# A change to a kernel

A Trainium2 kernel in raw Bass. Each change is traced through the code before it is run; then its result is given, and at the end why.

## The inputs

From the reference program:

~~~python
D_MODEL = 2048
BATCH = 1
SEQ = 256
DEPTH = 1
DEC_BATCH = 8
DEC_SEQ = 16
PAST_LEN = 128
CHUNK = 64
Q_BLOCK = 128
SPARSE_Q_BLOCK = CHUNK
MLA_HEADS = D_MODEL // 256
MLA_NOPE = 128
MLA_ROPE = 64
MLA_V = 128
KV_LORA = 512
DSA_HEADS = D_MODEL // 256
DSA_HEAD_DIM = 128
IDX_HEADS = 16
IDX_DIM = 64
TOPK_MAX = 256
N_BUCKETS = 32
MAX_DISTANCE = 128
ROPE_THETA = 10000.0
EPS = 1e-6
WIDTH_A = MLA_HEADS * MLA_V
WIDTH_B = DSA_HEADS * DSA_HEAD_DIM
MIX_WIDTH = WIDTH_A + WIDTH_B
IN_SPLITS = (MLA_HEADS * (MLA_NOPE + MLA_ROPE), KV_LORA, MLA_ROPE, WIDTH_A,
             WIDTH_B, WIDTH_B, WIDTH_B, IDX_HEADS * IDX_DIM, IDX_DIM, IDX_HEADS, WIDTH_B)
IN_WIDTH = sum(IN_SPLITS)
kernel_name = "hybrid_mla_dsa_streaming_step"
_drawn_inputs = setup_inputs
def setup_inputs(seed: int = 0) -> dict:
    key = jax.random.key(seed)
    ks = jax.random.split(key, 24)
    nrm = lambda k, shape, s=1.0: jax.random.normal(k, shape, jnp.float32) * s
    return {
        "x_prompt": nrm(ks[0], (BATCH, SEQ, D_MODEL)),
        "x_sample": nrm(ks[1], (DEC_BATCH, DEC_SEQ, D_MODEL)),
        "cache_mla_ckv": nrm(ks[2], (DEPTH, DEC_BATCH, PAST_LEN, KV_LORA)),
        "cache_mla_krope": nrm(ks[3], (DEPTH, DEC_BATCH, PAST_LEN, MLA_ROPE)),
        "cache_dsa_k": nrm(ks[4], (DEPTH, DEC_BATCH, PAST_LEN, DSA_HEADS, DSA_HEAD_DIM)),
        "cache_dsa_v": nrm(ks[5], (DEPTH, DEC_BATCH, PAST_LEN, DSA_HEADS, DSA_HEAD_DIM)),
        "cache_idx_k": nrm(ks[6], (DEPTH, DEC_BATCH, PAST_LEN, IDX_DIM)),
        "c_prompt": nrm(ks[7], (BATCH, D_MODEL)),
        "c_sample": nrm(ks[8], (DEC_BATCH, D_MODEL)),
        "w_ada": nrm(ks[9], (DEPTH, D_MODEL, 3 * D_MODEL), 0.5 * D_MODEL ** -0.5),
        "b_ada": nrm(ks[10], (DEPTH, 3 * D_MODEL), 0.02),
        "ln_gain": 1.0 + nrm(ks[11], (DEPTH, D_MODEL), 0.02),
        "w_in": nrm(ks[12], (DEPTH, D_MODEL, IN_WIDTH), D_MODEL ** -0.5),
        "mla_kv_gain": 1.0 + nrm(ks[13], (DEPTH, KV_LORA), 0.02),
        "w_uk": nrm(ks[14], (DEPTH, MLA_HEADS, MLA_NOPE, KV_LORA), KV_LORA ** -0.5),
        "w_uv": nrm(ks[15], (DEPTH, MLA_HEADS, MLA_V, KV_LORA), KV_LORA ** -0.5),
        "rel_bias": nrm(ks[16], (N_BUCKETS, DSA_HEADS), 0.5),
        "out_gain_a": 1.0 + nrm(ks[17], (DEPTH, WIDTH_A), 0.02),
        "out_gain_b": 1.0 + nrm(ks[18], (DEPTH, WIDTH_B), 0.02),
        "w_out": nrm(ks[19], (DEPTH, MIX_WIDTH, D_MODEL), MIX_WIDTH ** -0.5),
        "final_gain": 1.0 + nrm(ks[20], (D_MODEL,), 0.02),
    }
def setup_inputs(seed=0):
    import zlib
    import numpy as np
    out = dict(_drawn_inputs(seed))
    spreads = {}
    factors = {'mla_kv_gain': 7.98,
     'out_gain_a': 156.158,
     'out_gain_b': 162.162,
     'final_gain': 23.331,
     'cache_mla_ckv': 8.0,
     'cache_mla_krope': 8.0}
    for name, (base, spread) in spreads.items():
        noise = np.random.default_rng([zlib.crc32(name.encode()), seed]).standard_normal(out[name].shape)
        drawn = base * np.exp(spread * noise) if base else spread * noise
        out[name] = __import__('jax').numpy.asarray(drawn.astype(out[name].dtype))
    for name, factor in factors.items():
        out[name] = (out[name] * factor).astype(out[name].dtype)
    return out
~~~

## The kernel

This version passes the check below. Parts that the changes do not touch are left out, as marked.

~~~python
from contextlib import ExitStack
import numpy as np
import concourse.bass as bass
from concourse import mybir
F32 = mybir.dt.float32
F32R = mybir.dt.float32r
ALU = mybir.AluOpType
ACT = mybir.ActivationFunctionType
AX = mybir.AxisListType
P = 128
D = 2048
KT = D // P
NT = 3
TOK = NT * P
SEQ, DB, DS, PAST = 256, 8, 16, 128
HEADS, HD, ROPE, LORA = 8, 128, 64, 512
# ... lines 17 to 28 left out
IDX_SCALE = float(IE) ** -0.5 * float(IH) ** -0.5
# ... lines 30 to 77 stand in the diff
    "st": "T", "ss": "S", "sp": "S", "so": "O", "oa": "O", "ysq": "O",
# ... lines 79 to 81 left out
ROUNDS = [(2, 0, 3), (2, 3, 2)] + [(1, 3 * n, 3) for n in range(2)] + [(1, 6, 2)]
ROUNDS += [(0, 3 * n, 3) for n in range(2)] + [(0, 6, 2)]
def plan():
    rows = [[] for _ in UNITS]
    def put(u, *steps):
        rows[u] += steps
    def run(u, kind, n, stride=1):
        for i in range(n):
# ... lines 90 to 112 stand in the diff
    u = LAST_UNIT["misc", 0] + 1
# ... lines 114 to 129 left out
        for kind, lag in (("mp", 0), ("mt", 1), ("mv", 2)):
            if 0 <= h - lag < HEADS:
                put(u + h, (kind, h - lag))
    put(u, ("ld_krc", 0))
# ... lines 134 to 144 stand in the diff
        for kind, lag in (("sp", 1), ("st", -1), ("so", 2), ("ss", 0)):
# ... lines 146 to 156 left out
    run(u, "ysq", 8)
# ... lines 158 to 166 stand in the diff
            put(u + i, ("iacc", i - 1))
# ... lines 168 to 174 left out
    put(u - 7, ("ld_k", 0), ("ld_k", 1))
# ... lines 176 to 185 stand in the diff
                put(u + n, (kind, n - lag))
        if 2 <= n + 2 < DB:
# ... lines 188 to 216 stand in the diff
    count, table = {"S": 0, "T": 0, "O": 0}, {}
    for row in PLAN:
        for kind, i in row:
# ... lines 220 to 228 left out
    per = 2 if n < 8 else 4
# ... lines 230 to 238 left out
    eye = np.eye(P, dtype=np.float32)
# ... lines 240 to 271 left out
def program(nc, i, o, ctx):
    base = -(-nc.sbuf_base // 64) * 64
    end = base
    def fixed(name, shape, dt=F32):
        nonlocal end
        t = nc.alloc_sbuf_tensor_at(name, shape, dt, offset=end)
        end += -(-4 * int(np.prod(shape[1:])) // 64) * 64
# ... lines 279 to 287 stand in the diff
    rep = fixed("rep", [P, DB, P])
# ... lines 289 to 293 left out
    modT = fixed("modT", [P, 2, KT, 9])
    gcol = fixed("gcol", [P, 32])
# ... lines 296 to 299 left out
    stat = fixed("stat", [P, 64])
    ssq_y = fixed("ssq_y", [P, NT, 4])
    u0 = end
    def at(name, kib, shape, dt=F32):
        off = u0 + int(kib * 1024)
        assert off + 4 * int(np.prod(shape[1:])) <= 229344, name
        return nc.alloc_sbuf_tensor_at(name, shape, dt, offset=off)
    wuvT = at("wuvT", 0, [P, CB, HEADS * HD])
# ... lines 308 to 321 stand in the diff
    qrr = at("qrr", 52, [P, NT, HEADS, ROPE])
# ... lines 323 to 340 left out
    stage = at("stage", 76, [P, NT, 512])
# ... lines 342 to 357 left out
    rl = at("rl", 58, [P, 512])
# ... lines 359 to 365 stand in the diff
    vp = at("vp", 28, [P, 2, HEADS * HD])
# ... lines 367 to 370 left out
    qbd = at("qbd", 58, [P, HEADS, P])
    modG = [at("modG0", 12, [P, D // 2]), at("modG1", 58, [P, D // 2])]
    res = at("res", 28, [P, NT, D])
# ... lines 374 to 384 stand in the diff
        if name not in sems:
            sems[name] = ctx.enter_context(nc.semaphore(name))
        return sems[name]
    raw_loaded = [sem(f"raw_loaded{n}") for n in range(RAW)]
    hi_ready, lo_ready, unit_used = sem("hi_ready"), sem("lo_ready"), sem("unit_used")
    proj_free = [sem(f"proj_free{n}") for n in range(NPB)]
    full = {b: sem(f"bank_{b}_full") for b in "STO"}
    free = {b: sem(f"bank_{b}_free") for b in "STO"}
    w_in = i["w_in"][0].rearrange("(k p) n -> p k n", p=P)
# ... lines 394 to 400 stand in the diff
    def unit_sources(kind, j, k0, k1):
        ks = slice(k0, k1)
        if kind == "ada":
            return [(0, 512, w_ada[:, ks, j * 512:(j + 1) * 512])]
        if kind == "wo":
            return [(0, 512, w_out[:, ks, j * 512:(j + 1) * 512])]
        if kind == "misc":
            return [(0, 64, w_in[:, ks, KR0:KR0 + 64]), (64, 80, w_in[:, ks, KI0:KI0 + 80])]
        if kind == "qr":
# ... lines 410 to 416 stand in the diff
    landed = [16 * sum(parts[v] for v in range(u % RAW, u + 1, RAW)) for u in range(len(UNITS))]
    x_rows = [i["x_prompt"][0].rearrange("(t p) d -> p t d", p=P), i["x_sample"].rearrange("b t d -> (b t) d")]
    out_rows = {
# ... lines 420 to 424 left out
        "vb": (o["v_p"][0, 0].rearrange("(t p) h d -> p t (h d)", p=P), o["v_s"][0].rearrange("b t h d -> (b t) (h d)")),
# ... lines 426 to 432 stand in the diff
    def emptied(eng, kind, n, b=None):
        b = b or STEP_BANKS[kind][-1]
        eng.wait_ge(free[b], USES[kind, n, b] + 1)
    def moved(eng, kind, j):
# ... lines 437 to 461 stand in the diff
            for name, cols in (("y_lo", slice(0, D // 2)), ("y_hi", slice(D // 2, D))):
                sp.wait_ge(sem(name), t + 1)
                sp.dma_start(rows[:, cols], res[:, t, cols]).then_inc(sem("y_out"), 16)
        sp.wait_ge(sem("y_out"), 16 * 2 * NT)
    @block.gpsimd
    def _(pool):
        pool.memset(ones[:], 1.0).then_inc(sem("ones_set"), 1)
# ... lines 469 to 474 stand in the diff
# ... lines 475 to 499 left out
        def rk(_):
# ... lines 501 to 507 left out
            for j in range(HEADS):
                load(wcol[DS * j:DS * (j + 1), :, :],
# ... lines 510 to 517 stand in the diff
            load(wuv[:, h % 2, :], i["w_uv"][0, h], f"wuv_in{h % 2}")
# ... lines 519 to 544 left out
# ... lines 545 to 576 stand in the diff
                filled(pool, "dso", b - 1)
            load(vc[:], i["cache_dsa_v"][0, b].rearrange("s h d -> s (h d)"), "vc_in")
            load(vnew[0:DS, :], o["v_s"][0, b].rearrange("t h d -> t (h d)"), "vnew_in")
        def ld_res(_):
# ... lines 581 to 606 stand in the diff
    def _(act):
        chain = sem("act_chain")
        links = [0]
        def link(ins):
            links[0] += 1
            ins.then_inc(chain, 1)
            act.wait_ge(chain, links[0])
        def copy(out, in_, scale=1.0, func=ACT.Copy, **kw):
            return nc.scalar.activation(out, in_, func, scale=scale, **kw)
        def split(u):
# ... lines 617 to 619 left out
            if u >= SPLIT:
                act.wait_ge(unit_used, u - SPLIT + 1)
            w = per * unit_cols(kind)
            copy(w_hi[:, u % SPLIT, 0:w], raw[:, u % RAW, 0:w]).then_inc(hi_ready, 1)
        def evict(c, u):
            kind, j, per, nb = CHUNKS[c][:4]
# ... lines 626 to 650 stand in the diff
                    ins = copy(misc[:, n, :], src[:, 0:144])
# ... lines 652 to 674 left out
                    act.wait_ge(sem("xsq"), 2 * t + g)
                nc.scalar.activation(sqx[:], x_sb[:, t, g * 1024:(g + 1) * 1024], ACT.Square,
                                     accum_out=stat[:, 2 * t + g:2 * t + g + 1]).then_inc(sem("xsq"), 1)
# ... lines 678 to 720 left out
        def expo(kind, nth, e, n_parts, src=None):
# ... lines 722 to 763 left out
        def ysq(n):
# ... lines 765 to 772 left out
            nc.scalar.activation(osq[:, n % 2, :], src[:, n % 8, :], ACT.Square).then_inc(sem("osq_ready"), 1)
            if n % 8 == 7:
                filled(act, "ysq", n, "O")
# ... lines 776 to 783 stand in the diff
            act.wait_ge(sem("y_done"), n + 1)
            src = o_aT if n < 8 else o_bT
            copy(hT_hi[:, n, :], src[:, n % 8, :]).then_inc(sem("hT_hi_ready"), 1)
# ... lines 787 to 805 left out
        def ks(b):
# ... lines 807 to 809 left out
            copy(kcT[:, 0:4, 0:P], bank["T"][:].rearrange("p (h s) -> p h s", s=P)).then_inc(free["T"], 1)
        def gbc(n):
            filled(act, "gbc", n, "T")
            copy(gateB[:, n % 2, 512 * (n // 2):512 * (n // 2 + 1)], bank["T"][:]).then_inc(free["T"], 1)
        steps = {"gains": gains, "bias": bias, "xsq": xsq, "xr": xr, "xT": xT, "h": h, "ckn": ckn, "ckT": ckT, "kiT": kiT_,
                 "qrT": qrT_, "qrsT": qrsT_, "vm": vm_, "mp": mp, "mt": mt, "krc": krc_, "st": st, "ss": ss, "sp": sp,
# ... lines 816 to 831 stand in the diff
# ... lines 832 to 848 left out
    def _(dve):
        chain = sem("dve_chain")
        links = [0]
        def link(ins):
            links[0] += 1
            ins.then_inc(chain, 1)
            dve.wait_ge(chain, links[0])
        V = nc.vector
        def split(u):
            c, k = UNITS[u]
# ... lines 859 to 865 stand in the diff
            sums = stat[:, 0:6].rearrange("p (t g) -> p t g", g=2)
            link(V.tensor_reduce(stat[:, 8:11], sums, AX.X, ALU.add))
            V.tensor_scalar(stat[:, 8:11], stat[:, 8:11], 1.0 / D, EPS, ALU.mult, ALU.add).then_inc(sem("xms"), 1)
# ... lines 869 to 875 stand in the diff
            V.tensor_copy(wuvT[:, :, HD * h_:HD * (h_ + 1)],
# ... lines 877 to 892 stand in the diff
            link(V.tensor_tensor(smp, smp, modT[:, 1, kt, 1:9].unsqueeze(2).broadcast_to([P, DB, DS]), ALU.mult))
            V.tensor_tensor(smp, smp, modT[:, 0, kt, 1:9].unsqueeze(2).broadcast_to([P, DB, DS]),
                            ALU.add).then_inc(sem("h_ready"), 1)
            dve.wait_ge(sem("hT_hi_ready"), kt + 1)
            V.tensor_tensor(hT_lo[:, kt, :], xsT[:, kt, :], hT_hi[:, kt, :].bitcast(F32),
                            ALU.subtract).then_inc(sem("hT_ready"), 1)
# ... lines 899 to 907 left out
        def rotate(out, src, cos, sin, w):
# ... lines 909 to 919 left out
# ... lines 920 to 926 stand in the diff
            V.tensor_copy(kid[:, :, 1, :], misc[:, :, 64:128])
            V.tensor_scalar(wis[:], misc[:, :, 128:144], IDX_SCALE, None, ALU.mult).then_inc(sem("rk_ready"), 1)
# ... lines 929 to 943 left out
                ins = V.tensor_tensor_reduce(probs[:, e, p0:p0 + w], bank["S"][:, p0:p0 + w], mask(p0, w), 1.0,
                                             -BIG, ALU.add, ALU.max, stat[:, 40 + 2 * e + s0:41 + 2 * e + s0])
# ... lines 946 to 982 left out
            V.tensor_reduce(stat[:, 32 + 2 * e:33 + 2 * e], bank["S"][:, 0:NKEY], AX.X, ALU.max,
                            negate=True).then_inc(sem(kind + "_max"), 1)
# ... lines 985 to 1003 left out
        def y(n):
            src = o_aT if n < 8 else o_bT
            blk = src[:, n % 8, :]
# ... lines 1007 to 1013 stand in the diff
            V.tensor_tensor(hT_lo[:, n, :], src[:, n % 8, :], hT_hi[:, n, :].bitcast(F32),
                            ALU.subtract).then_inc(sem("hT_ready"), 1)
# ... lines 1016 to 1082 left out
                 "tk": tk, "kl": kl, "ks": ks, "dso": dso}
# ... lines 1084 to 1095 stand in the diff
            if u + LEAD < len(UNITS):
# ... lines 1097 to 1099 left out
                    steps[name](n)
# ... lines 1101 to 1118 stand in the diff
                                    ALU.mult).then_inc(proj_free[b], 1)
# ... lines 1120 to 1125 stand in the diff
                        link(V.tensor_reduce(stat[:, 52 + t:53 + t], ssq_y[:, t, :], AX.X, ALU.add))
                        V.tensor_scalar(stat[:, 52 + t:53 + t], stat[:, 52 + t:53 + t], 1.0 / D, EPS, ALU.mult,
                                        ALU.add).then_inc(sem("fms"), 1)
# ... lines 1129 to 1137 left out
    def _(pe):
        mm, tr = nc.tensor.matmul, nc.tensor.transpose
        def take(kind, n, b):
            if USES[kind, n, b]:
                pe.wait_ge(free[b], USES[kind, n, b])
# ... lines 1143 to 1156 stand in the diff
                    for m, w in enumerate((hi_, lo_)):
                        ins = mm(banks[0][0:66, :], cs[:, per * k + n, :], w[:, n, :], start=first and n == m == 0,
# ... lines 1159 to 1171 stand in the diff
            else:
                for blk in range(2):
                    cols = slice(P * blk, P * (blk + 1))
# ... lines 1175 to 1187 left out
        def xT(n):
            t, g = n % NT, n // NT
# ... lines 1190 to 1196 stand in the diff
            out = take("uvT", h_, "S")
            for q in range(CB):
                ins = tr(out[:, P * q:P * (q + 1)], wuv[:, h_ % 2, P * q:P * (q + 1)], eye[:])
# ... lines 1200 to 1212 stand in the diff
# ... lines 1213 to 1432 left out
        def dso(b):
# ... lines 1434 to 1437 left out
            for h_ in range(HEADS):
                cols, q = slice(HD * h_, HD * (h_ + 1)), slice(DS * h_, DS * (h_ + 1))
                mm(out[:, q], vc[:, cols], probsT[:, b % 2, q], start=True, stop=False)
                ins = mm(out[:, q], vnew[0:DS, cols], probsT[0:DS, b % 2, P + DS * h_:P + DS * (h_ + 1)],
# ... lines 1442 to 1450 stand in the diff
        steps = {"gains": gains, "bias": bias, "xT": xT, "uvT": uvT, "modT": modT_, "ckT": ckT, "kiT": kiT_, "qrT": qrT_,
                 "qrsT": qrsT_, "ukT": ukT, "kn": kn, "vm": vm_, "mp": mp, "mt": mt, "mv": mv, "ql": ql, "krc": krc_,
                 "st": st, "ss": ss, "sp": sp, "so": so, "oa": oa, "ysq": ysq, "kic": kic_, "ip": ip, "is": is_,
# ... lines 1454 to 1463 stand in the diff
# ... lines 1464 to 1480 left out
    arrays, ins, outs = {}, {}, {}
    for name in _INS:
        arrays[f"in_{name}"] = _np.ascontiguousarray(inputs[name])
        ins[name] = None
    for name, a in constants().items():
        arrays[f"in_{name}"] = _np.ascontiguousarray(a)
        ins[name] = None
    for name in ins:
        a = arrays[f"in_{name}"]
        ins[name] = nc.dram_tensor(f"in_{name}", a.shape, mybir.dt.from_np(a.dtype), kind="ExternalInput").ap()
# ... lines 1491 to 1495 left out
~~~

## The check

Each version is built for the chip and then run in the instruction-level simulator with its race detector on. The run must end, and the outputs must be finite and agree with the reference within bounds. A version can fail by a data race, a semaphore race, a deadlock, NaN or inf, wrong values, a read of memory that it has not written, or a refusal by the build. The simulator fills memory that was never written with NaN and refuses most reads of bytes that still belong to an earlier tile.

## Change 1, to the kernel above

~~~diff
--- before.py
+++ after.py
@@ -30,48 +30,69 @@
 NDELTA = 2 * SEQ
 QA0, CKV0, KR0, GA0 = 0, 1536, 2048, 2112
 QB0, KB0, VB0, QI0, KI0, WI0, GB0 = 3136, 4160, 5184, 6208, 7232, 7296, 7312
-RAW, SPLIT = 4, 3
+RAW, SPLIT = 6, 4
 LEAD = SPLIT - 1
 UCOL = 1024
 NPB = 5
-HALF = KT // 2
+GL = 4
+MQ = 4
 def chunks():
-    out = [("ada", c, 2, 1, 0, KT) for c in (0, 1, 4, 5, 2)] + [("kbh", 0, 2, NT, 0, HALF)]
-    out += [("ada", 3, 2, 1, 0, KT), ("ada", 6, 2, 1, 0, KT)] + [("kbh", 1, 2, NT, 0, HALF)]
-    out += [("ada", 7, 2, 1, 0, KT)]
-    out += [("kb", j, 2, NT, HALF, KT) for j in range(2)]
-    out += [("ckv", 0, 2, NT, 0, KT), ("misc", 0, 4, NT, 0, KT), ("qr", 0, 2, NT, 0, KT)]
-    out += [("qn", j, 4, 2, 0, KT) for j in range(4)]
-    out += [("vb", j, 2, NT, 0, KT) for j in range(2)]
-    for kind in ("ga", "qi", "qb", "gb"):
-        out += [(kind, j, 4, 2, 0, KT) for j in range(4)]
-    out += [("ada", c, 2, 1, 0, KT) for c in range(8, 12)]
-    out += [("wo", c, 2, NT, 0, KT) for c in range(4)]
+    out = [("ada", c, 2, 1) for c in (0, 4)] + [("kb", 0, 2, NT)] + [("ada", c, 2, 1) for c in (1, 5, 2, 6, 3, 7)]
+    out += [("ga", 0, 4, 2), ("ckv", 0, 2, NT), ("misc", 0, 4, NT), ("qr", 0, 2, NT)]
+    out += [("qn", j, 4, 2) for j in range(4)]
+    out += [("kb", 1, 2, NT)] + [("vb", j, 2, NT) for j in range(2)]
+    out += [("ga", j, 4, 2) for j in range(1, 4)]
+    for kind in ("qi", "qb", "gb"):
+        out += [(kind, j, 4, 2) for j in range(4)]
+    out += [("ada", c, 2, 1) for c in range(8, 12)]
+    out += [("wo", c, 2, NT) for c in range(4)]
     return out
 CHUNKS = chunks()
+CHUNK_OF = {ch[:2]: c for c, ch in enumerate(CHUNKS)}
+TAIL = 3
 def units():
-    count = [(ch[5] - ch[4]) // ch[2] for ch in CHUNKS]
-    rest = [[(c, k) for k in range(count[c])] for c in range(len(CHUNKS))]
-    by_kind = {ch[:2]: c for c, ch in enumerate(CHUNKS)}
-    out = [u for c in range(4) for u in rest[c]]
-    ada = [u for j in (2, 3, 6, 7) for u in rest[by_kind["ada", j]]]
-    keys = [u for j in range(2) for u in rest[by_kind["kbh", j]]]
-    out += ada[:ADA_AHEAD]
-    for n, u in enumerate(keys):
-        out += [u] + ada[ADA_AHEAD + 3 * n:ADA_AHEAD + 3 * n + 3]
-    out += ada[ADA_AHEAD + 3 * len(keys):]
-    return out + [u for c in range(by_kind["kb", 0], len(CHUNKS)) for u in rest[c]]
-ADA_AHEAD = 6
+    def of(kind, j):
+        c = CHUNK_OF[kind, j]
+        return [(c, k) for k in range(KT // CHUNKS[c][2])]
+    keys, gates = of("kb", 0), of("ga", 0)
+    out = of("ada", 0) + of("ada", 4)
+    for q in range(1, 4):
+        ada = of("ada", q) + of("ada", 4 + q)
+        out += ada[:6] + [keys[2 * q - 2]] + ada[6:11] + [keys[2 * q - 1]] + ada[11:]
+    out += gates[:3] + keys[6:] + gates[3:]
+    ga1, ada8 = CHUNK_OF["ga", 1], CHUNK_OF["ada", 8]
+    for c in range(CHUNK_OF["ckv", 0], ga1):
+        out += of(*CHUNKS[c][:2])
+    dense = [u for c in range(ga1, ada8) for u in of(*CHUNKS[c][:2])]
+    ada = [u for c in range(8, 12) for u in of("ada", c)]
+    for n, u in enumerate(dense):
+        out.append(u)
+        if n % 2 and len(ada) > TAIL:
+            out.append(ada.pop(0))
+    out += ada
+    for c in range(4):
+        out += of("wo", c)
+    return out
 UNITS = units()
 FIRST_UNIT = {ch[:2]: UNITS.index((c, 0)) for c, ch in enumerate(CHUNKS)}
-LAST_UNIT = {ch[:2]: UNITS.index((c, (ch[5] - ch[4]) // ch[2] - 1)) for c, ch in enumerate(CHUNKS)}
-CHUNK_OF = {ch[:2]: c for c, ch in enumerate(CHUNKS)}
-BANKS, BEFORE = [], []
-for _ch in CHUNKS:
-    _at = sum(len(x) for x in BANKS)
-    _mine = [(_at + _n) % NPB for _n in range(_ch[3])]
-    BEFORE.append([sum(x.count(_b) for x in BANKS) for _b in _mine])
-    BANKS.append(_mine)
+LAST_UNIT = {ch[:2]: UNITS.index((c, KT // ch[2] - 1)) for c, ch in enumerate(CHUNKS)}
+def banks():
+    out, before, ring = [], [], 0
+    for kind, j, _, nb in CHUNKS:
+        if kind == "ada":
+            mine = [3 + "041526378".index(str(j)) % 2 if j < 8 else 4]
+        elif (kind, j) == ("ga", 0):
+            mine = [3, 4]
+        elif nb == 2:
+            mine = [0, 1] if out[-1][0] == 2 else [2, 3]
+        else:
+            mine = [(ring + n) % NPB for n in range(nb)]
+            if kind != "kb" or j:
+                ring += nb
+        before.append([sum(x.count(b) for x in out) for b in mine])
+        out.append(mine)
+    return out, before
+BANKS, BEFORE = banks()
 STEP_BANKS = {
     "gains": "S", "bias": "O", "xT": "T", "uvT": "S", "modT": "S", "ckT": "T", "kiT": "S", "qrT": "T", "qrsT": "TO",
     "ukT": "T", "kn": "O", "vm": "O", "mp": "S", "mt": "T", "mv": "O", "ql": "O", "krc": "T",
@@ -90,23 +111,23 @@
             rows[u + stride * i].append((kind, i))
     put(0, ("ld_x", 0))
     put(1, ("ld_small", 0))
-    put(6, ("gains", 0))
-    put(7, ("bias", 0))
-    run(9, "xsq", NT)
-    put(12, ("xr", 0))
-    run(13, "xT", 12)
-    run(18, "ld_uv", 8, 2)
-    run(26, "uvT", 8, 2)
-    u = FIRST_UNIT["ada", 2] - 1
-    put(u, ("modT", 0), ("h", 0), ("h", 1))
-    run(u + 1, "h", 0)
-    for n in range(2, HALF):
-        put(u + n, ("h", n))
-    u = LAST_UNIT["ada", 7]
-    put(u, ("modT", 1), ("h", 8), ("h", 9), ("h", 10))
-    for n in range(11, KT):
-        put(u + (n - 9) // 2, ("h", n))
-    put(u + 6, ("bias_rd", 0))
+    run(4, "xsq", NT)
+    put(7, ("xr", 0))
+    run(8, "xT", NT)
+    put(12, ("gains", 0))
+    put(13, ("bias", 0))
+    for g in range(1, 4):
+        for t in range(NT):
+            put(14 + 5 * g + t, ("xT", NT * g + t))
+    for q in range(4):
+        u = LAST_UNIT["ada", MQ + q]
+        put(u, ("modT", q))
+        for n in range(MQ):
+            put(u + 1 + (n if q < 3 else n // 2), ("h", MQ * q + n))
+    put(40, ("bias_rd", 0))
+    for n in range(HEADS):
+        put(52 + 3 * n, ("ld_uv", n))
+        put(54 + 3 * n, ("uvT", n))
     u = LAST_UNIT["ckv", 0] + 1
     put(u, ("ckn", 0))
     run(u + 1, "ckT", NT)
@@ -134,11 +155,10 @@
     for n in range(HEADS):
         put(u + HEADS + n // 2, ("ld_uk", HEADS + n))
     u += HEADS + 2
-    for n in range(HEADS):
-        put(u + n // 2, ("ql", n))
+    run(u, "ql", HEADS)
     run(u, "krc", 2)
-    u += HEADS // 2
-    put(u, ("ld_ck", 0), ("ld_ck", 1), ("ld_ck", 2))
+    u += HEADS
+    put(u - 1, ("ld_ck", 0), ("ld_ck", 1), ("ld_ck", 2))
     put(u + 1, ("st", 0))
     u += 2
     for n in range(DB + 2):
@@ -158,9 +178,9 @@
     run(u + 6, "kic", 2)
     u = max(u + 8, LAST_UNIT["ga", 3] + 2)
     for i in range(8):
-        put(u + i - 1, ("ld_g", i))
+        put(max(u + i - 3, u - 1), ("ld_g", i))
         put(u + i, ("y", i))
-    assert u + 8 < LAST_UNIT["qi", 3]
+    assert u + 8 < FIRST_UNIT["qb", 0]
     u = LAST_UNIT["qi", 3] + 1
     for i in range(9):
         if i:
@@ -176,10 +196,10 @@
     put(u + 1, ("kl", 0))
     put(u + 2, ("kl", 1), ("ld_k", 2))
     put(u + 4, ("kl", 2))
-    u += len(ROUNDS)
+    u = max(u + len(ROUNDS), LAST_UNIT["qb", 3] + 1)
     put(u - 1, ("ld_kc", 0))
     put(u, ("ks", 0), ("ld_kc", 1))
-    u = max(u + 1, LAST_UNIT["qb", 3] + 1)
+    u += 1
     for n in range(DB + 2):
         for kind, lag in (("dsp", 1), ("dso", 2), ("ds", 0), ("ks", -1)):
             if 0 <= n - lag < DB and (kind, n - lag) != ("ks", 0):
@@ -188,29 +208,31 @@
             put(u + n, ("ld_kc", n + 2))
         if n < DB:
             put(u + n, ("ld_vc", n))
-    u += DB + 2
-    put(u, ("ld_v", 0))
+    u += DB
+    put(u + 2, ("ld_v", 0))
     for h in range(HEADS + 2):
         for kind, lag in (("dp", 0), ("dt", 1), ("dv", 2)):
             if 0 <= h - lag < HEADS:
                 put(u + h, (kind, h - lag))
     u += HEADS + 2
     put(u + 1, ("ld_res", 0))
-    w0 = FIRST_UNIT["wo", 0]
-    y0 = LAST_UNIT["gb", 3] + 2
-    for i in range(8):
-        put(y0 + i, ("yh", i))
-    put(u, ("ld_g", 8), ("ld_g", 9))
     for i in range(8):
         put(u + 1 + i // 2, ("ysq", 8 + i))
     for i in range(8):
-        if i >= 2:
-            put(u + 4 + i, ("ld_g", 8 + i))
-        put(u + 5 + i, ("y", 8 + i), ("yh", 8 + i))
-    assert u + 13 < w0
-    for i in range(6):
-        put(w0 - 4 + i // 2, ("gbc", i))
-    put(w0 - 1, ("gbc", 6), ("gbc", 7))
+        v = max(u + 5 + i // 2, LAST_UNIT["gb", i // 2] + (6 if i >= 6 else 2))
+        put(v - 2 - (i >= 6), ("ld_g", 8 + i))
+        put(v, ("y", 8 + i))
+    w0 = FIRST_UNIT["wo", 0]
+    assert v < w0 + 5
+    for i in range(4):
+        put(LAST_UNIT["gb", 3] + 1, ("yh", i))
+    for i in range(4, KT):
+        put(w0 + i // 2 - 2, ("yh", i))
+    for j in range(4):
+        put(u + 1 if j < 3 else w0, ("ld_gate", j))
+    put(w0, ("ld_fgain", 0))
+    for i in range(8):
+        put(u + 5 + i if i < 6 else w0 + i - 3, ("gbc", i))
     return rows
 PLAN = plan()
 def uses():
@@ -279,9 +301,10 @@
         return t
     hT_hi = fixed("hT_hi", [P, KT, TOK], F32R)
     hT_lo = fixed("hT_lo", [P, KT, TOK], F32R)
+    raw_at = end
     raw = fixed("raw", [P, RAW, UCOL])
+    w_lo = nc.alloc_sbuf_tensor_at("w_lo", [P, RAW, UCOL], F32R, offset=raw_at)
     w_hi = fixed("w_hi", [P, SPLIT, UCOL], F32R)
-    w_lo = fixed("w_lo", [P, SPLIT, UCOL], F32R)
     cs = fixed("cs", [P, KT, 66], F32R)
     eye = fixed("eye", [P, P])
     rev = fixed("rev", [P, 2, P])
@@ -308,14 +331,14 @@
     x_sb = at("x_sb", 16, [P, NT, D])
     xsT = at("xsT", 40, [P, KT, TOK])
     modA = at("modA", 64, [P, 2 * D])
-    c_sb = at("c_sb", 80, [P, D])
-    part = at("part", 16, [P, 2, NT, 512])
-    cT = at("cT", 56, [P, KT, 9])
+    c_rows = at("c_rows", 80, [P, 2, P])
+    xdiag = at("xdiag", 82, [P, NT, P])
+    cT = at("cT", 56, [P, 9, KT])
     gains_in = at("gains_in", 88, [P, P])
     relb = at("relb", 88.5, [P, HEADS])
     onehot = at("onehot", 89, [P, NDELTA])
     biasv = at("biasv", 91, [P, NDELTA])
-    wuv = at("wuv", 80, [P, 2, LORA])
+    wuv = at("wuv", 24, [P, 2, LORA])
     kvg = at("kvg", 84, [P, LORA])
     ckvn = at("ckvn", 46, [P, NT, LORA])
     misc = at("misc", 68, [P, NT, 144])
@@ -359,7 +382,7 @@
     rls = at("rls", 60, [P, 2, NKEY])
     osq = at("osq", 62, [P, 2, TOK])
     rstd_y = at("rstd_y", 65, [P, TOK])
-    gl = at("gl", 66.5, [P, 2, TOK])
+    gl = at("gl", 66.5, [P, GL, TOK])
     q_bT = at("q_bT", 46, [P, HEADS, TOK])
     kT = at("kT", 0, [P, HEADS, TOK])
     kload = at("kload", 62, [P, 2, HEADS * HD])
@@ -374,11 +397,12 @@
     gateB = at("gateB", 0, [P, 2, D])
     fgain = at("fgain", 70, [P, D])
     gtmp = at("gtmp", 52, [P, NT, 512])
-    sqf = at("sqf", 78, [P, 512])
+    sqf = at("sqf", 62, [P, 512])
     ps = [nc.alloc_psum_tensor(f"proj{n}", [P, 512], F32) for n in range(NPB)]
     bank = {n: nc.alloc_psum_tensor(f"bank{n}", [P, 512], F32) for n in "STO"}
     bias_d = nc.dram_tensor("bias_scratch", [HEADS, NDELTA], F32).ap()
     wi_d = nc.dram_tensor("wi_scratch", [P, IH], F32).ap()
+    gate_d = nc.dram_tensor("ada_gate_scratch", [18, D], F32).ap()
     g_d = nc.dram_tensor("gate_scratch", [16, P, TOK], F32).ap()
     sems = {}
     def sem(name):
@@ -394,7 +418,7 @@
     w_ada = i["w_ada"][0].rearrange("(k p) n -> p k n", p=P)
     w_out = i["w_out"][0].rearrange("(k p) n -> p k n", p=P)
     def unit_cols(kind):
-        return 144 if kind == "misc" else 512 if kind in ("ada", "ckv", "qr", "kbh", "kb", "vb", "wo") else 256
+        return 144 if kind == "misc" else 512 if kind in ("ada", "ckv", "qr", "kb", "vb", "wo") else 256
     def unit_view(t, slot, kind, per):
         n = unit_cols(kind)
         return t[:, slot, 0:per * n].rearrange("p (k n) -> p k n", n=n)
@@ -410,7 +434,7 @@
             return None
         if kind == "qn":
             return [(n * P, P, w_in[:, ks, QA0 + 192 * (2 * j + n):QA0 + 192 * (2 * j + n) + P]) for n in range(2)]
-        c0, w = {"ckv": (CKV0, 512), "kbh": (KB0, 512), "kb": (KB0, 512), "vb": (VB0, 512), "ga": (GA0, 256), "qi": (QI0, 256),
+        c0, w = {"ckv": (CKV0, 512), "kb": (KB0, 512), "vb": (VB0, 512), "ga": (GA0, 256), "qi": (QI0, 256),
                  "gb": (GB0, 256), "qb": (QB0, 256)}[kind]
         return [(0, w, w_in[:, ks, c0 + j * w:c0 + (j + 1) * w])]
     parts = [2 if CHUNKS[c][0] in ("misc", "qr", "qn") else 1 for c, _ in UNITS]
@@ -426,7 +450,7 @@
     }
     def last_unit(u):
         c, k = UNITS[u]
-        return k == (CHUNKS[c][5] - CHUNKS[c][4]) // CHUNKS[c][2] - 1
+        return k == KT // CHUNKS[c][2] - 1
     def filled(eng, kind, n, b=None):
         b = b or STEP_BANKS[kind][-1]
         eng.wait_ge(full[b], USES[kind, n, b] + 1)
@@ -437,25 +461,31 @@
         c = CHUNK_OF[kind, j]
         for b, before in zip(BANKS[c], BEFORE[c]):
             eng.wait_ge(proj_free[b], before + 1)
+    staged = [ch[:2] for ch in CHUNKS if ch[0] in ("kb", "ga", "vb", "gb")]
+    staged_count = {ch: 16 * sum(2 if x[0] in ("kb", "vb") else 1 for x in staged[:n + 1]) for n, ch in
+                    enumerate(staged)}
+    staged_out, gate_out = sem("staged_out"), sem("gate_out")
+    def stored(eng, kind, j):
+        eng.wait_ge(staged_out, staged_count[kind, j])
     block = ctx.enter_context(nc.Block())
     @block.sync
     def _(sp):
+        sp.dma_start(c_rows[:, 0, :], i["c_sample"].rearrange("j (k p) -> (j k) p", p=P)).then_inc(sem("c_in"), 16)
+        sp.dma_start(c_rows[0:KT, 1, :], i["c_prompt"].rearrange("j (k p) -> (j k) p", p=P)).then_inc(sem("c_in"), 16)
         sp.dma_start(eye[:], i["c_eye"]).then_inc(sem("eye_in"), 16)
-        sp.dma_start(c_sb[0:1, :], i["c_prompt"]).then_inc(sem("c_in"), 16)
-        sp.dma_start(c_sb[1:9, :], i["c_sample"]).then_inc(sem("c_in"), 16)
         for u, (c, k) in enumerate(UNITS):
-            kind, j, per, _, kt0, _ = CHUNKS[c]
+            kind, j, per, _ = CHUNKS[c]
             slot = u % RAW
             if u >= RAW:
-                sp.wait_ge(lo_ready, u - RAW + 1)
+                sp.wait_ge(unit_used, u - RAW + 1)
             dst = unit_view(raw, slot, kind, per)
             if kind == "qr":
                 for n in range(per):
-                    kt = kt0 + per * k + n
+                    kt = per * k + n
                     src = w_in[:, kt, QA0:QA0 + 192 * HEADS].rearrange("p (h e) -> p h e", e=192)[:, :, P:192]
                     sp.dma_start(dst[:, n].rearrange("p (h e) -> p h e", e=ROPE), src).then_inc(raw_loaded[slot], 16)
             else:
-                for at0, w, src in unit_sources(kind, j, kt0 + per * k, kt0 + per * (k + 1)):
+                for at0, w, src in unit_sources(kind, j, per * k, per * (k + 1)):
                     sp.dma_start(dst[:, :, at0:at0 + w], src).then_inc(raw_loaded[slot], 16)
         for t in range(NT):
             rows = out_rows["y"][0][:, t] if t < 2 else out_rows["y"][1]
@@ -469,6 +499,7 @@
         def load(dst, src, name):
             pool.dma_start(dst, src).then_inc(sem(name), 16)
         def ld_x(_):
+            pool.wait_ge(sem("c_in"), 32)
             load(x_sb[:, 0:2, :], x_rows[0], "x_in")
             load(x_sb[:, 2, :], x_rows[1], "x_in")
         def ld_small(_):
@@ -510,8 +541,7 @@
                      bass.AP(wi_d.tensor, 2 * j, [[IH, DS], [IH * DS, DB], [1, 2]]), "wcol_in")
         def ld_uv(h):
             if h == 0:
-                pool.wait_ge(sem("c_silu"), 1)
-                pool.wait_ge(sem("cT_pe"), 1)
+                filled(pool, "xT", 11)
                 load(kvg[:], bass.AP(i["mla_kv_gain"].tensor, 0, [[0, P], [1, LORA]]), "kvg_in")
             if h >= 2:
                 filled(pool, "uvT", h - 2)
@@ -545,32 +575,30 @@
         def ld_g(n):
             if n == 0:
                 filled(pool, "oa", 1)
-            if n >= 2:
-                pool.wait_ge(sem("y_done"), n - 1)
+            if n >= GL:
+                pool.wait_ge(sem("y_done"), n - GL + 1)
             if n == 8:
-                filled(pool, "ks", DB - 1)
-            pool.wait_ge(sem("g_out"), 16 * (n // 2 + 1))
-            load(gl[:, n % 2, :], g_d[n], f"gl_in{n % 2}")
+                filled(pool, "dt", HEADS - 1)
+            stored(pool, "ga" if n < 8 else "gb", n // 2 % 4)
+            load(gl[:, n % GL, :], g_d[n], f"gl_in{n % GL}")
         def ld_k(t):
             if t == 0:
                 pool.wait_ge(sem("y_done"), 8)
-                pool.wait_ge(sem("kb_out"), 64)
+                stored(pool, "kb", 1)
             if t >= 2:
                 filled(pool, "kl", t - 2)
             load(kload[:, t % 2, :], out_rows["kb"][0][:, t] if t < 2 else out_rows["kb"][1], f"kload_in{t % 2}")
         def ld_v(_):
-            pool.wait_ge(sem("vb_out"), 64)
+            stored(pool, "vb", 1)
             filled(pool, "dso", DB - 1)
             load(vp[:], out_rows["vb"][0], "vp_in")
-            for n in range(2):
-                load(modG[n][18:19, :], i["b_ada"][0:1, 2 * D + 1024 * n:2 * D + 1024 * (n + 1)], "modG_in")
         def ld_kc(b):
             n = NT + b
             filled(pool, *(("kl", n - 2) if n - 2 < NT else ("ks", n - 2 - NT)))
             load(kload[:, n % 2, :], i["cache_dsa_k"][0, b].rearrange("s h d -> s (h d)"), f"kload_in{n % 2}")
         def ld_vc(b):
             if b == 0:
-                pool.wait_ge(sem("vb_out"), 64)
+                stored(pool, "vb", 1)
                 pool.wait_ge(sem("nsel_ready"), NT)
                 filled(pool, "is", DB - 1)
             else:
@@ -581,26 +609,37 @@
             filled(pool, "dv", HEADS - 1)
             load(res[:, 0:2, :], x_rows[0], "res_in")
             load(res[:, 2, :], x_rows[1], "res_in")
-            load(fgain[:], bass.AP(i["final_gain"].tensor, 0, [[0, P], [1, D]]), "res_in")
+        def ld_gate(j):
+            if j == 0:
+                for n in range(2):
+                    load(modG[n][18:19, :], i["b_ada"][0:1, 2 * D + 1024 * n:2 * D + 1024 * (n + 1)], "modG_in0")
+            pool.wait_ge(gate_out, 16 * (j + 1))
+            load(modG[j // 2][0:18, 512 * (j % 2):512 * (j % 2 + 1)], gate_d[:, 512 * j:512 * (j + 1)], f"modG_in{j}")
+        def ld_fgain(_):
+            stored(pool, "gb", 3)
+            load(fgain[:], bass.AP(i["final_gain"].tensor, 0, [[0, P], [1, D]]), "fgain_in")
         steps = {f.__name__: f for f in (ld_x, ld_small, bias, bias_rd, ckn, rk, ld_uv, ld_uk, ld_krc, ld_ck, ld_cn,
-                                         ld_kic, ld_g, ld_k, ld_v, ld_kc, ld_vc, ld_res)}
+                                         ld_kic, ld_g, ld_k, ld_v, ld_kc, ld_vc, ld_res, ld_gate, ld_fgain)}
         for u, (c, k) in enumerate(UNITS):
             kind, j = CHUNKS[c][:2]
-            if last_unit(u) and kind in ("kb", "vb", "ga", "gb"):
+            if last_unit(u) and (kind, j) in staged_count:
                 moved(pool, kind, j)
                 if kind in ("kb", "vb"):
                     cols = slice(512 * j, 512 * (j + 1))
-                    pool.dma_start(out_rows[kind][0][:, :, cols], stage[:, 0:2, :]).then_inc(sem(kind + "_out"), 16)
-                    pool.dma_start(out_rows[kind][1][:, cols], stage[:, 2, :]).then_inc(sem(kind + "_out"), 16)
+                    pool.dma_start(out_rows[kind][0][:, :, cols], stage[:, 0:2, :]).then_inc(staged_out, 16)
+                    pool.dma_start(out_rows[kind][1][:, cols], stage[:, 2, :]).then_inc(staged_out, 16)
                 else:
                     n = 2 * j + (8 if kind == "gb" else 0)
                     pool.dma_start(g_d[n:n + 2].rearrange("n p t -> p n t"),
-                                   stage[:, 0:2, 0:TOK]).then_inc(sem("g_out"), 16)
+                                   stage[:, 0:2, 0:TOK]).then_inc(staged_out, 16)
+            if last_unit(u) and kind == "ada" and j >= 8:
+                moved(pool, kind, j)
+                pool.dma_start(gate_d[:, 512 * (j - 8):512 * (j - 7)], stage[0:18, 2, :]).then_inc(gate_out, 16)
             for name, n in PLAN[u]:
                 if name in steps:
                     steps[name](n)
-        pool.wait_ge(sem("kb_out"), 64)
-        pool.wait_ge(sem("vb_out"), 64)
+        stored(pool, "gb", 3)
+        pool.wait_ge(gate_out, 64)
         pool.wait_ge(sem("ckv_out"), 32)
         pool.wait_ge(sem("kr_out"), 64)
     @block.scalar
@@ -626,25 +665,19 @@
             act.wait_ge(unit_used, u + 1)
             if kind == "qi" and j == 0:
                 filled(act, "oa", 1)
-            if kind == "vb":
-                act.wait_ge(sem("vb_out"), 32) if j else act.wait_ge(sem("kr_out"), 64)
-            if kind in ("ga", "gb"):
-                if kind == "ga" and j == 0:
-                    act.wait_ge(sem("vb_out"), 64)
-                else:
-                    act.wait_ge(sem("g_out"), 16 * (j + (4 if kind == "gb" else 0)))
+            if (kind, j) in staged_count:
+                n = staged.index((kind, j))
+                if n:
+                    stored(act, *staged[n - 1])
+                if (kind, j) == ("kb", 1):
+                    act.wait_ge(sem("kr_out"), 64)
+            if kind == "ada" and j >= 8:
+                act.wait_ge(gate_out, 16 * (j - 8)) if j > 8 else stored(act, "vb", 1)
             for n, b in enumerate(BANKS[c]):
                 src = ps[b]
                 if kind == "ada":
-                    dst = modA[0:18, 512 * j:512 * (j + 1)] if j < 8 else \
-                        modG[j // 10][0:18, 512 * (j % 2):512 * (j % 2 + 1)]
-                    if j == 8:
-                        filled(act, "dso", DB - 1)
+                    dst = modA[0:18, 512 * j:512 * (j + 1)] if j < 8 else stage[0:18, 2, :]
                     ins = copy(dst, src[0:18, :])
-                elif kind == "kbh":
-                    if n == j == 0:
-                        emptied(act, "xT", 11)
-                    ins = copy(part[:, j, n, :], src[:])
                 elif kind == "ckv":
                     ins = copy(ckvn[:, n, :], src[:])
                 elif kind == "misc":
@@ -776,8 +809,8 @@
                 nc.scalar.activation(rstd_y[:], bank["O"][:, 0:TOK], ACT.Sqrt, scale=1.0 / (HEADS * HD),
                                      bias=stat[:, 62:63]).then_inc(free["O"], 1)
         def y(n):
-            act.wait_ge(sem(f"gl_in{n % 2}"), 16 * (n // 2 + 1))
-            nc.scalar.activation(gl[:, n % 2, :], gl[:, n % 2, :], ACT.Silu).then_inc(sem("gl_silu"), 1)
+            act.wait_ge(sem(f"gl_in{n % GL}"), 16 * (n // GL + 1))
+            nc.scalar.activation(gl[:, n % GL, :], gl[:, n % GL, :], ACT.Silu).then_inc(sem("gl_silu"), 1)
         def yh(n):
             if n == 0:
                 act.wait_ge(unit_used, LAST_UNIT["gb", 3] + 1)
@@ -816,16 +849,19 @@
                  "ysq": ysq, "y": y, "yh": yh, "kic": kic_, "ip": ip, "is": is_, "kl": kl, "dp": dp, "dt": dt,
                  "ks": ks, "ds": ds, "dsp": dsp, "gbc": gbc}
         act.wait_ge(sem("stat_set"), 1)
-        act.wait_ge(sem("c_in"), 32)
-        nc.scalar.activation(c_sb[0:9, :], c_sb[0:9, :], ACT.Silu).then_inc(sem("c_silu"), 1)
-        act.wait_ge(sem("cT_ready"), 1)
-        copy(cs[:, :, 0:9], cT[:]).then_inc(sem("cs_hi"), 1)
+        copy(stat[:, 63:64], stat[:, 61:62], func=ACT.Silu)
+        act.wait_ge(sem("cT_pe"), 1)
+        flat = cT[:].rearrange("p j k -> p (j k)")
+        copy(flat[:, KT:9 * KT], bank["S"][:, 0:P], func=ACT.Silu)
+        link(copy(flat[:, 0:KT], bank["S"][:, P:P + KT], func=ACT.Silu))
+        act.wait_ge(sem("cs_zero"), 1)
+        copy(cs[:, :, 0:9], cT[:].rearrange("p j k -> p k j")).then_inc(sem("cs_hi"), 1)
         for u in range(LEAD):
             split(u)
         for u, (c, k) in enumerate(UNITS):
             if u + LEAD < len(UNITS):
                 split(u + LEAD)
-            if last_unit(u) and CHUNKS[c][0] not in ("kb", "wo"):
+            if last_unit(u) and CHUNKS[c][0] != "wo":
                 evict(c, u)
             for name, n in PLAN[u]:
                 if name in steps:
@@ -859,7 +895,7 @@
             kind, j, per = CHUNKS[c][:3]
             dve.wait_ge(hi_ready, u + 1)
             w = per * unit_cols(kind)
-            V.tensor_tensor(w_lo[:, u % SPLIT, 0:w], raw[:, u % RAW, 0:w], w_hi[:, u % SPLIT, 0:w].bitcast(F32),
+            V.tensor_tensor(w_lo[:, u % RAW, 0:w], raw[:, u % RAW, 0:w], w_hi[:, u % SPLIT, 0:w].bitcast(F32),
                             ALU.subtract).then_inc(lo_ready, 1)
         def xr(_):
             dve.wait_ge(sem("xsq"), 2 * NT)
@@ -869,7 +905,7 @@
             dve.wait_ge(sem("xrms"), 1)
             link(V.reciprocal(stat[:, 12:15], stat[:, 12:15]))
             for t in range(NT):
-                V.tensor_scalar(x_sb[:, t, :], x_sb[:, t, :], stat[:, 12 + t:13 + t], None,
+                V.tensor_scalar(xdiag[:, t, :], eye[:], stat[:, 12 + t:13 + t], None,
                                 ALU.mult).then_inc(sem("xs_ready"), 1)
         def uvT(h_):
             filled(dve, "uvT", h_, "S")
@@ -877,16 +913,16 @@
                           bank["S"][:].rearrange("p (k v) -> p k v", v=HD)).then_inc(free["S"], 1)
         def modT_(n):
             filled(dve, "modT", n)
-            half = modT[:, :, HALF * n:HALF * (n + 1), :]
-            V.tensor_copy(half, bank["S"][:, 0:2 * HALF * 9].rearrange("p (a k j) -> p a k j", a=2, j=9)
+            part = modT[:, :, MQ * n:MQ * (n + 1), :]
+            V.tensor_copy(part, bank["S"][:, 0:2 * MQ * 9].rearrange("p (a k j) -> p a k j", a=2, j=9)
                           ).then_inc(free["S"], 1)
             emptied(dve, "modT", n)
             emptied(dve, "gains", 0)
-            link(V.scalar_tensor_tensor(out=half[:, 1], in0=half[:, 1], scalar=1.0, in1=gcol[:, HALF * n:HALF * (n + 1)]
-                                        .unsqueeze(2).broadcast_to([P, HALF, 9]), op0=ALU.add, op1=ALU.mult))
+            link(V.scalar_tensor_tensor(out=part[:, 1], in0=part[:, 1], scalar=1.0, in1=gcol[:, MQ * n:MQ * (n + 1)]
+                                        .unsqueeze(2).broadcast_to([P, MQ, 9]), op0=ALU.add, op1=ALU.mult))
         def h(kt):
-            if kt == 0:
-                emptied(dve, "xT", 11)
+            if kt % MQ == 0:
+                emptied(dve, "xT", NT * (kt // MQ) + NT - 1)
             smp = xsT[:, kt, SEQ:TOK].rearrange("p (b t) -> p b t", t=DS)
             V.tensor_scalar(xsT[:, kt, 0:SEQ], xsT[:, kt, 0:SEQ], modT[:, 1, kt, 0:1], modT[:, 0, kt, 0:1],
                             ALU.mult, ALU.add)
@@ -920,7 +956,7 @@
             return V.tensor_tensor(out[..., 32:64], t[2], t[3], ALU.add)
         def rk(_):
             moved(dve, "misc", 0)
-            dve.wait_ge(sem("kb_out"), 64)
+            stored(dve, "ga", 0)
             link(rotate(krd[:, :, 0, :], misc[:, :, 0:ROPE], cossin[:, 0], cossin[:, 1], NT * 32))
             V.tensor_copy(krd[:, :, 1, :], krd[:, :, 0, :])
             V.tensor_copy(kid[:, :, 0, :], misc[:, :, 64:128])
@@ -1007,7 +1043,7 @@
             link(V.scalar_tensor_tensor(out=blk, in0=blk, scalar=gcol[:, KT + n:KT + n + 1], in1=rstd_y[:],
                                         op0=ALU.mult, op1=ALU.mult))
             dve.wait_ge(sem("gl_silu"), n + 1)
-            V.tensor_tensor(blk, blk, gl[:, n % 2, :], ALU.mult).then_inc(sem("y_done"), 1)
+            V.tensor_tensor(blk, blk, gl[:, n % GL, :], ALU.mult).then_inc(sem("y_done"), 1)
         def yh(n):
             src = o_aT if n < 8 else o_bT
             dve.wait_ge(sem("hT_hi_ready"), KT + n + 1)
@@ -1084,12 +1120,8 @@
         link(V.memset(stat[:], 0.0))
         V.memset(stat[:, 62:63], EPS).then_inc(sem("stat_set"), 1)
         V.memset(cs[:].bitcast(F32), 0.0).then_inc(sem("cs_zero"), 1)
-        dve.wait_ge(sem("cT_pe"), 1)
-        link(V.tensor_copy(cT[:].rearrange("p k j -> p (k j)"), bank["S"][:, 0:KT * 9]))
-        dve.wait_ge(sem("cs_zero"), 1)
-        V.tensor_copy(stat[:, 63:64], stat[:, 61:62]).then_inc(sem("cT_ready"), 1)
         dve.wait_ge(sem("cs_hi"), 1)
-        V.tensor_tensor(cs[:, :, 9:18], cT[:], cs[:, :, 0:9].bitcast(F32), ALU.subtract).then_inc(sem("cs_ready"), 1)
+        V.tensor_tensor(cs[:, :, 9:18], cT[:].rearrange("p j k -> p k j"), cs[:, :, 0:9].bitcast(F32), ALU.subtract).then_inc(sem("cs_ready"), 1)
         for u in range(LEAD):
             split(u)
         for u, (c, k) in enumerate(UNITS):
@@ -1101,18 +1133,11 @@
             if not last_unit(u):
                 continue
             kind, j = CHUNKS[c][:2]
-            if kind == "kb":
-                dve.wait_ge(unit_used, u + 1)
-                moved(dve, "kbh", j)
-                if j:
-                    dve.wait_ge(sem("kb_out"), 32)
-                for t, b in enumerate(BANKS[c]):
-                    V.tensor_tensor(stage[:, t, :], ps[b][:], part[:, j, t, :], ALU.add).then_inc(proj_free[b], 1)
             if kind == "wo":
                 cols = slice(512 * j, 512 * (j + 1))
                 dve.wait_ge(unit_used, u + 1)
                 if j == 0:
-                    dve.wait_ge(sem("res_in"), 48)
+                    dve.wait_ge(sem("res_in"), 32)
                 emptied(dve, "gbc", 7)
                 for t, b in enumerate(BANKS[c]):
                     V.tensor_tensor(gtmp[:, t, :], ps[b][:], gateB[:, t // 2, cols],
@@ -1120,6 +1145,8 @@
                     dve.wait_ge(proj_free[b], BEFORE[c][t] + 1)
                     V.tensor_tensor(res[:, t, cols], res[:, t, cols], gtmp[:, t, :],
                                     ALU.add).then_inc(sem("res_ready"), 1)
+                if j == 0:
+                    dve.wait_ge(sem("fgain_in"), 16)
                 for t in range(NT):
                     dve.wait_ge(sem("fsq"), NT * j + t + 1)
                     if j == 3:
@@ -1143,14 +1170,16 @@
             return bank[b]
         def products(u):
             c, k = UNITS[u]
-            kind, j, per, nb, kt0, kt1 = CHUNKS[c]
+            kind, j, per, nb = CHUNKS[c]
             pe.wait_ge(lo_ready, u + 1)
-            hi_, lo_ = unit_view(w_hi, u % SPLIT, kind, per), unit_view(w_lo, u % SPLIT, kind, per)
+            hi_, lo_ = unit_view(w_hi, u % SPLIT, kind, per), unit_view(w_lo, u % RAW, kind, per)
             first, final = k == 0, last_unit(u)
             banks = [ps[b] for b in BANKS[c]]
             def clear(n):
                 if first and BEFORE[c][n]:
                     pe.wait_ge(proj_free[BANKS[c][n]], BEFORE[c][n])
+            if (kind, j) in (("kb", 0), ("ga", 0)) or kind == "wo":
+                pe.wait_ge(sem("hT_ready"), per * (k + 1) + (KT if kind == "wo" else 0))
             if kind == "ada":
                 clear(0)
                 for n in range(per):
@@ -1159,13 +1188,11 @@
                                  stop=final and n == per - 1 and m == 1)
             elif nb == NT:
                 ncol = unit_cols(kind)
-                if (kind, j) in (("kbh", 0), ("kb", 0), ("wo", 0)):
-                    pe.wait_ge(sem("hT_ready"), kt0 + per * (k + 1) + (KT if kind == "wo" else 0))
                 for t in range(NT):
                     rows = slice(P * t, P * (t + 1))
                     clear(t)
                     for n in range(per):
-                        kt = kt0 + per * k + n
+                        kt = per * k + n
                         for m, (a, w) in enumerate(((hT_hi, hi_), (hT_hi, lo_), (hT_lo, hi_))):
                             ins = mm(banks[t][:, 0:ncol], a[:, kt, rows], w[:, n, :], start=first and n == m == 0,
                                      stop=final and n == per - 1 and m == 2)
@@ -1190,7 +1217,8 @@
             pe.wait_ge(sem("xs_ready"), NT)
             out = take("xT", n, "T")
             for q in range(4):
-                ins = tr(out[:, P * q:P * (q + 1)], x_sb[:, t, P * (4 * g + q):P * (4 * g + q + 1)], eye[:])
+                ins = mm(out[:, P * q:P * (q + 1)], x_sb[:, t, P * (4 * g + q):P * (4 * g + q + 1)], xdiag[:, t, :],
+                         start=True, stop=True)
             ins.then_inc(full["T"], 1)
         def uvT(h_):
             pe.wait_ge(sem(f"wuv_in{h_ % 2}"), 16 * (h_ // 2 + 1))
@@ -1200,13 +1228,13 @@
             ins.then_inc(full["S"], 1)
         def modT_(n):
             pe.wait_ge(sem("const_in"), 16 * 7)
-            for j in (0, 1, 4, 5) if n == 0 else (2, 3, 6, 7):
-                moved(pe, "ada", j)
+            moved(pe, "ada", n)
+            moved(pe, "ada", MQ + n)
             out = take("modT", n, "S")
             for a in range(2):
-                for q in range(HALF):
-                    m = (a * HALF + q) * 9
-                    col = a * D + P * (HALF * n + q)
+                for q in range(MQ):
+                    m = (a * MQ + q) * 9
+                    col = a * D + P * (MQ * n + q)
                     ins = mm(out[:, m:m + 9], modA[0:19, col:col + P], modsel[0:19, 0:9], start=True, stop=True)
             ins.then_inc(full["S"], 1)
         def ckT(t):
@@ -1442,9 +1470,7 @@
                          start=False, stop=True)
             ins.then_inc(full["O"], 1)
         def gbc(n):
-            if n == 0:
-                pe.wait_ge(sem("modG_in"), 32)
-            moved(pe, "ada", 8 + n // 2)
+            pe.wait_ge(sem(f"modG_in{n // 2}"), 16 if n > 1 else 48)
             out = take("gbc", n, "T")
             mm(out[:], modsel[0:19, 9 + P * (n % 2):9 + P * (n % 2 + 1)], modG[n // 4][0:19, 512 * (n // 2 % 2):512 * (n // 2 % 2 + 1)],
                start=True, stop=True).then_inc(full["T"], 1)
@@ -1454,10 +1480,9 @@
                  "iacc": iacc, "kl": kl, "ks": ks, "dp": dp, "dt": dt, "dv": dv, "ds": ds, "dsp": dsp, "dso": dso,
                  "gbc": gbc}
         pe.wait_ge(sem("eye_in"), 16)
-        pe.wait_ge(sem("c_silu"), 1)
-        for kt in range(KT):
-            ins = tr(bank["S"][:, 9 * kt:9 * kt + 9], c_sb[0:9, P * kt:P * (kt + 1)], eye[0:9, 0:9])
-        ins.then_inc(sem("cT_pe"), 1)
+        pe.wait_ge(sem("c_in"), 32)
+        tr(bank["S"][:, 0:P], c_rows[:, 0, :], eye[:])
+        tr(bank["S"][:, P:P + KT], c_rows[0:KT, 1, :], eye[0:KT, 0:KT]).then_inc(sem("cT_pe"), 1)
         pe.wait_ge(sem("cs_ready"), 1)
         pe.wait_ge(sem("ones_set"), 1)
         for u in range(len(UNITS)):
~~~

### Trace

1. The hunks, in order.
 - `RAW, SPLIT = 6, 4`, `GL = 4`, `MQ = 4`. `chunks`, `units` and `banks` are rewritten: `ada` moves to PSUM banks 3 and 4, `kbh` goes, and `ada` 8-11 are interleaved with the dense chunks.
 - `plan`: rows change for `xT`, `modT`, `h`, `ld_uv`, `ql`, `ld_g`, `y`, `yh` and `gbc`; `ld_gate` and `ld_fgain` are new.
 - SBUF: `w_lo` lies on `raw`; `c_rows` and `xdiag` are new; `cT` is reshaped; `wuv` moves to 24 and `sqf` to 62; `gl` has `GL` slots. `gate_d` is new in DRAM.
 - sync: `c_rows` loads; a slot's reload waits on `unit_used`.
 - gpsimd: `staged_out` and `gate_out` replace `kb_out`, `vb_out` and `g_out`.
 - scalar: stage waits, the gate eviction, the opening Silu from bank S.
 - vector: `split` in place, `xdiag`, `modT` in quarters, the `kb` branch removed, a `fgain_in` wait.
 - tensor: `xT` as a matmul, `modT` by quarter, `gbc` on `modG_in{j}`, new opening transposes.

2. Fixed space: before, 4 + 3 + 3 slots of 4 KiB; now 6 + 4, with `w_lo` inside `raw`. Both come to 40 KiB, so `u0` stays.

3. Can a `w_lo` slot be reloaded while TensorE reads it? Unit 6 reloads slot 0 after `sp.wait_ge(unit_used, u - RAW + 1)`, that is 1, so unit 0 is used. The in-place subtraction follows `dve.wait_ge(hi_ready, u + 1)`, after ScalarE's read. Slot 0 of `w_hi` is rewritten for unit 4 after `unit_used` 1. These hold.

4. Unit rows: `ada` 0 and 4 fill rows 0-15; the three quarters fill 16-33, 34-51 and 52-69; `gates[:3]` take 70-72, `keys[6:]` 73-74, the last gate 75, `ckv` 76-83. For `kb` 0, k=0 at row 22 needs `hT_ready` 2, and `h` 0-1 are at rows 16-17. k=2 at row 40 needs 6, with `h` 5 at row 35. k=7 at row 74 needs 16, with `h` 14-15 at row 71. VectorE's `split` at row 71 needs only unit 70, so no cycle forms.

5. Banks: `ada` 0,1,2,3 use bank 3 and 4,5,6,7 use bank 4; `kb` 0 stays open on 0-2 meanwhile. `ga` 0 on [3, 4] has four earlier uses on each. Later `ckv` [0,1,2], `misc` [3,4,0], `qr` [1,2,3], `qn` alternating [2,3] and [0,1], `kb` 1 [4,0,1], `vb` [2,3,4] and [0,1,2]. From `ga` 1 the two-bank chunks use only 0-3, so `ada` 8-11 own bank 4. Unit order agrees with `BEFORE` on every bank.

6. Opening: the two transposes follow `c_in` 32 and `eye_in` 16. ScalarE reads bank S after `cT_pe` and fills `cT` as (j, k); `cs` waits `cs_zero`; VectorE waits `cs_hi`. TensorE's later writes to bank S follow `cs_ready`. Layout and order agree.

7. `xT`: `x_sb` block as lhsT against the diagonal `xdiag` gives the transposed block scaled by each token's factor. `xdiag` spans 82-83.5 KiB, clear of `modA` (64-80), `c_rows` (80-81) and `kvg` (84-86). Its `eye` read is ordered through `eye_in`, `cT_pe` and `cs_hi`; TensorE waits `xs_ready` 3. `wuv` at 24-28 lies in `x_sb` (16-40), and `filled(pool, "xT", 11)` closes that.

8. Stage, 76-82 KiB, overlaps `modA` columns 3072-4095. Its first writer is the `kb` 0 eviction, after `unit_used` for row 74. `modT` 3 on TensorE is at row 69, and the Trainium skill (TensorE page) states that matmuls start and complete in program order. Counts on `staged_out`: `kb` 0 32, `ga` 0 48, `kb` 1 80, `vb` 112 and 144, `ga` to 192, `gb` to 256; each eviction waits for the preceding store. The ScalarE eviction branch that now serves `kb` is in left-out lines; nothing rests on it here.

9. The gate path: ScalarE writes `stage[0:18, 2, :]`, which `ga` and `gb` never touch (`stage[:, 0:2, 0:TOK]`). `ada` 8 waits `stored(act, "vb", 1)`, later ones wait `gate_out`. `gbc` 0 and 1 need `modG_in0` at 48: two bias rows and the first gate block. Consistent.

10. The widened `gl`: one slot is 384 × 4 = 1536 B, 1.5 KiB. Four slots run from 66.5 to 72.5: slot 2 is 69.5-71, slot 3 is 71-72.5. `fgain = at("fgain", 70, [P, D])` is 8 KiB, 70-78. With two slots `gl` ended at 69.5, below `fgain`. Is the last `gl` use over before `fgain` is loaded?

11. Dense units: 15 chunks × 4 = 60. Of 32 `ada` units, 29 are popped, at n = 1 to 57, and 3 stay as tail. With L = `LAST_UNIT["gb", 3]`, `w0` = L + 4. For i = 6 and 7, `v = max(u + 5 + i // 2, ... + 6)` is at least L + 6 = `w0` + 2, and the assertion allows up to `w0` + 4. So `y` 14 and 15 run at rows `w0` + 2 to `w0` + 4, while `put(w0, ("ld_fgain", 0))` stands at row `w0`.

12. `ld_g` 14 and 15 are at `v - 3`, from `w0` - 1 to `w0` + 1, and load slots 14 % 4 = 2 and 3. `ld_fgain` waits only `stored(pool, "gb", 3)`, a count that `ld_g(14)` waits for too. Take v = `w0` + 2: GpSimd issues both `gl` loads and then the `fgain` load, with no wait on `gl_in2`, `gl_in3`, `gl_silu` or `y_done` 16. They share 70-72.5 KiB. The DMA page of the Trainium skill says that two DMAs on one queue may finish their writes in either order unless the issuer waits on the first's completion semaphore.

13. Does a consumer's wait order it instead? ScalarE waits `gl_in2` at 64, then applies Silu in place on slot 2; VectorE multiplies after `gl_silu`. Neither waits for, nor is awaited by, the `fgain` DMA, whose `fgain_in` is first awaited in `wo` 0 on VectorE. If v is larger, the `gl` loads are issued after `fgain` instead, again with no wait on `fgain_in`. Both placements leave the same bytes unordered.

14. `sqf` at 62-64 lies in `osq` (62-65). `fgain` over stage (76-78) is closed by `stored(pool, "gb", 3)`. What lay at 69.5-72.5 for `ld_g` 2 and 3 is partly in left-out lines.

15. Weighing: the rings, bank orders and opening close. The `fgain` load against `gl` slots 2 and 3 for `y` 14 and 15 is unordered for every value of v that the assertion admits. The race detector should report it before any value comparison. Damaged gate values or damaged `fgain` would be the secondary effect. The forecast is a data race in SBUF.

Verdict before the run: it fails with a data race (chance of passing: 4 in 100).

### Result

The version failed with a data race.

~~~text
RaceCondition: Single-core race (core 0)
WRITE(fgain_140) without proper synchronization with prior op WRITE(gl_126) that updates gl_in2 to 64, but this WRITE only waited on gl_in2 >= 48. Both are SDMA packets (numbered per (queue, engine) ring, over the whole run, in the order their producers registered them): prior is packets on SWDGE queue 0 (qPoolDynamic) engines 0,1,2,3,4,5,6,7,8,9,10,11,12,13,14,15 (#152 on engine 0); current is packets on SWDGE queue 0 (qPoolDynamic) engines 0,1,2,3,4,5,6,7,8,9,10,11,12,13,14,15 (#155 on engine 0): same ring (engine 0), but no packet from #152 up to (not including) #155 carries DMB or WB, and  [cut]
Prior Instruction I-989 :  PL DMACopy wait:S[staged_out]>=256 out=[dt.float32@gl_126_set+768:[[1536, 128], [1, 384]]] in=[dt.float32@gate_scratch_set+688128:[[384, 128], [1, 384]]] queue=qPoolDynamic mode=Copy oob_is_err=True cce_op=AluOpType.bypass single_packet=False ant_dge_precooked=False  update:S[gl_in2]+=16
Current Instruction I-996 :  PL DMACopy wait:S[staged_out]>=256 out=[dt.float32@fgain_140_set:[[2048, 128], [1, 2048]]] in=[dt.float32@in_final_gain_set:[[0, 128], [1, 2048]]] queue=qPoolDynamic mode=Copy oob_is_err=True cce_op=AluOpType.bypass single_packet=False ant_dge_precooked=False  update:S[fgain_in]+=16
~~~

## Trying a fix

Step 12 found it. I-989 is `ld_g(14)`: `gl_126` offset 768 is slot 2, and 688128 = 14 × 128 × 384. It raises `gl_in2` to 64, while I-996, `ld_fgain`, knows only 48. Waiting alone at row `w0` could deadlock; the load must also move.

~~~diff
--- before.py
+++ after.py
@@ -231,5 +231,5 @@
     for j in range(4):
         put(u + 1 if j < 3 else w0, ("ld_gate", j))
-    put(w0, ("ld_fgain", 0))
+    put(w0 + 5, ("ld_fgain", 0))
     for i in range(8):
         put(u + 5 + i if i < 6 else w0 + i - 3, ("gbc", i))
@@ -617,4 +617,5 @@
             load(modG[j // 2][0:18, 512 * (j % 2):512 * (j % 2 + 1)], gate_d[:, 512 * j:512 * (j + 1)], f"modG_in{j}")
         def ld_fgain(_):
+            pool.wait_ge(sem("y_done"), 16)
             stored(pool, "gb", 3)
             load(fgain[:], bass.AP(i["final_gain"].tensor, 0, [[0, P], [1, D]]), "fgain_in")
~~~

`y_done` 16 follows the last multiply, hence both Silus and both `gl` loads, so slots 2 and 3 are free. Row `w0` + 5 lies past `ld_g(15)`, at most `w0` + 1, and `y(15)`, at most `w0` + 4. VectorE first awaits `fgain_in` at `w0` + 7, so no cycle forms. The remaining risk is a second fault in the tail or wrong values from left-out lines, which the race hid. Chance of passing: 83 in 100.

The patched version passed the check.

The run confirms that the wait and the later row together close the race in the simulator, without a run on a chip; neither hunk was tested alone. That the load must also move was too strong: the message shows `ld_g(14)` issued before `ld_fgain`, and `ld_g(15)` is put in the same row as `ld_g(14)`, so a wait for `y_done` 16 at row `w0` would hold back neither load. Only v = `w0` + 4 would have made that wait circular. The patch cures the fault and keeps four `gl` slots. It gives up the overlap of the `fgain` load with the last gate loads and multiplies. Setting `GL` to 2 would also part the bytes, but takes back the widening.

## Why change 1 failed

The rule is in the message and on the Trainium skill's DMA page: within one ring, where as here no packet from the earlier up to the later carries DMB or WB, a later packet's write is not ordered after an earlier packet's write, so the second load needs an order of its own, such as a wait for the earlier load's full semaphore count, directly or through a chain of waits. Before the change, two slots ended at 69.5 KiB, below `fgain`, and no wait was needed. A chip could be harmed too: the gate bytes for `y` 14 could be overwritten, or `fgain` damaged (not run).

The trace in hindsight. The forecast was right, and steps 10 to 13 decided it. One side claim in step 13 is too wide: at v = `w0` + 3 the `gl` loads share row `w0` with `ld_fgain` but are put before it, so they are still issued first, and only v = `w0` + 4 reverses the order; the verdict does not depend on it. Recounted and agreeing: 60 dense units, 29 pops, `w0` = L + 4, `staged_out` to 256, and the bank lists. The result settles step 13's two cases: here the `gl` load was issued before the `fgain` load. The row `u` behind v rests on partly left-out lines. Step 8's `kb` eviction branch and step 14's earlier tenant of 69.5–72.5 were left open on such lines, and the patched version passing shows no fault there.

To carry over. When a ring of hand-placed SBUF slots is widened, recompute its end against every buffer at a fixed offset above it, and check that every access to the shared bytes through the other buffer, earlier or later, by DMA or by an engine, is ordered against the loads and uses of the new slots, directly or through a chain of waits.
